# A change to a kernel

A Trainium2 kernel in raw Bass. Each change is traced through the code before it is run; then its result is given, and at the end why.

## The inputs

From the reference program:

~~~python
D_MODEL = 1024
BATCH = 1
SEQ = 256
DEPTH = 2
GRID_W = 64
HEAD_DIM = 64
A_Q_HEADS = 8
A_KV_HEADS = 2
A_GROUP = A_Q_HEADS // A_KV_HEADS
B_HEADS = 4
B_V_DIM = 2 * HEAD_DIM
A_WIDTH = A_Q_HEADS * HEAD_DIM
B_WIDTH = B_HEADS * B_V_DIM
A_Q_COLS = A_Q_HEADS * HEAD_DIM
A_KV_COLS = A_KV_HEADS * HEAD_DIM
B_QK_COLS = 2 * B_HEADS * HEAD_DIM
B_V_COLS = B_HEADS * B_V_DIM
IN_COLS = A_Q_COLS + 2 * A_KV_COLS + 2 * B_QK_COLS + B_V_COLS
N_BRANCH = 2
D_FF = 2816
Q_BLOCK = 128
ROPE_THETA = 10000.0
ROPE_AXIS_DIM = HEAD_DIM // 2
N_ADA = 9
EPS = 1e-6
CTX_LEN = 256
MIX_HALF = D_MODEL // 2
RET_HEADS = 4
RET_DV = MIX_HALF // RET_HEADS
RET_DK = RET_DV // 2
RET_DECAY_BASE = 5
GLA_HEADS = 4
GLA_DV = MIX_HALF // GLA_HEADS
GLA_DK = GLA_DV // 2
GLA_GATE_RANK = 16
GLA_GATE_TAU = 16.0
SCAN_CHUNK = 64
RET_QK = RET_HEADS * RET_DK
RET_V = RET_HEADS * RET_DV
GLA_QK = GLA_HEADS * GLA_DK
GLA_V = GLA_HEADS * GLA_DV
ATT_HEAD_DIM = 64
ATT_Q_HEADS = D_MODEL // ATT_HEAD_DIM
def setup_inputs(seed=0):
    out = dict(first_inputs(seed))
    for name, value in second_inputs(seed + 1).items():
        if name != "x":
            out[name + "_2"] = value
    return out
def setup_inputs(seed=0):
    import zlib
    import numpy as np
    out = dict(_drawn_inputs(seed))
    spreads = {}
    factors = {'ada_b': 4.479,
     'norm_g': 7.278,
     'qk_g': 8.0,
     'lam_p': 8.0,
     'subln_g': 8.0,
     'b_gate': 24.742,
     'final_g': 2.777,
     'ev_gla_gk_b_2': 8.0,
     'ev_gla_norm_g_2': 91.068,
     'od_sink_2': 34.157,
     'ev_ret_theta_2': 6.468}
    for name, (base, spread) in spreads.items():
        noise = np.random.default_rng([zlib.crc32(name.encode()), seed]).standard_normal(out[name].shape)
        drawn = base * np.exp(spread * noise) if base else spread * noise
        out[name] = __import__('jax').numpy.asarray(drawn.astype(out[name].dtype))
    for name, factor in factors.items():
        out[name] = (out[name] * factor).astype(out[name].dtype)
    return out
~~~

## The kernel

This version passes the check below. Parts that the changes do not touch are left out, as marked.

~~~python
from contextlib import ExitStack
import numpy as np
import concourse.bass as bass
from concourse import mybir
F32 = mybir.dt.float32
F32R = mybir.dt.float32r
ALU = mybir.AluOpType
ACT = mybir.ActivationFunctionType
AX_X = mybir.AxisListType.X
P = 128
T = 256
D = 1024
# ... lines 13 to 73 left out
        self.sem, self.name, self.book, self.count = sem, name, book, 0
    def next(self, key):
        self.count += 1
        self.book[self.name, key] = self.count
        return 1
# ... lines 79 to 82 left out
    def at(self, key):
        if self.book["known"]:
            return self.book[self.name, key]
        return 1
def program(nc, A, out_ap, book):
    ctx = ExitStack()
    with ctx:
# ... lines 90 to 97 left out
        def signal(name):
            return Signal(sem(name), name, book)
# ... lines 100 to 115 left out
        arena = sb("arena", [P, 47 * 256])
# ... lines 117 to 122 left out
        R, Y = banks8[:, 0:4, :], banks8[:, 4:8, :]
# ... lines 124 to 132 left out
        def part(at, blocks, width=T):
# ... lines 134 to 168 left out
        stat = ecol[:, 80:160]
# ... lines 170 to 172 left out
        row_sum, row_rs, row_room = stat[:, 8:10], stat[:, 10:12], stat[:, 12:14]
# ... lines 174 to 197 left out
        NMOD = len(mods)
        first_vectors = (ada(0, 1), ada(0, 0))
        for i, vec in enumerate(first_vectors):
            mod_col[vec[5]] = NMOD + i
# ... lines 202 to 232 left out
        }
        for name, like in (("F1", "F0"), ("F2", "F0"), ("F3", "F0"), ("in1", "in0"), ("gate1", "gate0"), ("M0", "Mc")):
            STEPS[name] = STEPS[like]
        turn_at, step_n = {}, 0
        for name in ("F0", "in0", "gate0", "F1", "F2", "in1", "gate1", "F3", "evc", "evoc", "evx", "evox", "Mc", "M0", "M1"):
            for w, k in enumerate(STEPS[name]):
                if name[0] in "FM" and (step_n + k) // 8 > step_n // 8:
                    turn_at[name, w] = (step_n + k) // 8 - 1
                step_n += k
        assert step_n == 8 * NMOD
        turn_at["F1", 1], turn_at["F3", 1] = gate_vectors
        EVEN_TURNS = {"c": {7: even0, 10: even0 + 1}, "x": {8: even0 + 2, 10: even0 + 3}}
        def turn_banks(name, w):
            return R[:, 2:4, :] if w > (27 if name[0] == "F" else 23) else Y[:, 2:4, :]
        PHASES = [("F0", 33), ("in0", 9), ("gate0", 8), ("out0", 8), ("F1", 33),
                  ("F2", 33), ("in1", 9), ("gate1", 8), ("out1", 8), ("F3", 33),
                  ("evc", 12), ("evoc", 4), ("evx", 12), ("evox", 4), ("Mc", 32), ("M0", 32),
                  ("odc", 2), ("odx", 6), ("odo", 4), ("M1", 32)]
        first, n = {}, 0
        for name, k in PHASES:
            first[name] = n
            n += k
        NCH = n
        chunk_landed = [sem(f"chunk_landed{i}") for i in range(RING)]
        hi_done, lo_done, chunk_used = sem("hi_done"), sem("lo_done"), sem("chunk_used")
        mod_landed = [sem("mod_landed0"), sem("mod_landed1")]
        start_landed = [sem(f"start_landed{c}") for c in range(8)]
        ident_landed = sem("ident_landed")
        mod_step = sem("mod_step")
        mod_turned = sem("mod_turned")
        mod_taken = sem("mod_taken")
        param_landed, small_landed, base_landed = sem("param_landed"), sem("small_landed"), sem("base_landed")
        c_landed = sem("c_landed")
        table_landed = signal("table_landed")
        x_landed, ctx_landed = sem("x_landed"), sem("ctx_landed")
        first_step = [sem("first_step0"), sem("first_step1")]
        row_squared = sem("row_squared")
        lrw_landed = signal("lrw_landed")
        out_landed = sem("out_landed")
        gain_landed = sem("gain_landed")
# ... lines 273 to 278 stand in the diff
        act_chain, dve_chain, pe_chain = sem("act_chain"), sem("dve_chain"), sem("pe_chain")
        START = 1
        nparam = 16 * (len(wide_rows) + 4)
        hidp = hid[:].rearrange("p s f t -> p (s f) t")
        words = lambda ap: ap.rearrange("p b t -> p (b t)")
        rstd = hid[:, 2, 1, :]
        EVEN = {
            "proj": part(0, 24), "vtok": part(24, 8),
            "lrw": words(part(32, 2)).rearrange("p (k n) -> p k n", k=8),
            "gkw": arena[0:64, 34 * 256:35 * 256],
            "eb": [words(part(32, 1)), plain_rows[:, 2048:2304]], "ei": [words(part(33, 1)), plain_rows[:, 2304:2560]],
            "kt": [part(34 + i, 2, P) for i in range(2)],
            "la": words(part(37, 4)).rearrange("p (d t f) -> p d t f", d=2, t=2),
            "fin": words(part(41, 4)).rearrange("p (u e) -> p u e", u=8),
            "ke": [words(part(45 + i, 1)) for i in range(2)],
            "sm": [words(hidp[:, 2 * i:2 * i + 2, :]) for i in range(2)],
            "sq": words(hidp[:, 4:6, :]), "lr": hidp[0:64, 4, :],
            "sp": [words(part(4 + 2 * i, 2)).rearrange("p (c e) -> p c e", c=4) for i in range(2)],
            "qd": [part(16, 2), part(18, 2), plain_hs[:, 10:12, :]],
            "ki": [nraw[:, 6 + i, :] for i in range(2)],
        }
        ODD = {
            "q": part(0, 8), "k": part(8, 2, 512), "kdup": part(16, 4, 512),
            "vtok": part(12, 4), "p": [part(28 + 4 * i, 2, 512) for i in range(2)],
            "pt": [part(36 + 4 * i, 4) for i in range(2)],
        }
        one_block = lambda at: part(at, 1)[:, 0, :]
        beside_even = (part(24, 8), one_block(45), one_block(46), Y[:, 2, 0:T], Y[:, 3, 0:T])
        beside_mlp = (plain_xs[:], rstd, hid[:, 2, 0, :],
                      Y[:, 1, 0:T], Y[:, 0, 0:T])
        STATS = {"n6": beside_even, "lc0": beside_even, "lx0": beside_mlp, "lc1": beside_mlp,
                 "lx2": (nraw[:], one_block(40), one_block(41), R[:, 2, 0:T], one_block(42)),
                 "lx1": (part(24, 8), one_block(32), one_block(33), Y[:, 2, 0:T], Y[:, 3, 0:T])}
        alone = (nraw[:], rstd, hid[:, 2, 0, :], R[:, 1, 0:T], R[:, 0, 0:T])
        stats_of = lambda key: STATS.get(key, alone)
        PAIRED = ("n1", "n2", "n3", "n4", "n5")
        JOINED = ("n1", "n3", "n4")
        SINGLE = ("F0", ("in", 0), "F1", "F2", ("in", 1), "F3", "odx", "M1")
        FINE = ("n1", "n2", "n3", "n4", "n5", "lx2", "lx3")
        four_sum, shifted_sum, mean_square = R[:, 1, 0:T], R[:, 0, 0:T], hid[:, 0, 0, :]
        final_neg, final_part, final_sq, final_rs, final_t = (stat[:, 20 + 2 * i:22 + 2 * i] for i in range(5))
# ... lines 320 to 422 left out
                low = A["ev_w_in_2"][0].rearrange("(k p) n -> p k n", p=P)
                sp.dma_start(e["lrw"][:, :, 0:16], low[:, :, 3072:3088]).then_inc(key.sem, key.dma((which, 0)))
                sp.dma_start(e["lrw"][:, :, 16:48], low[:, :, 3072:3104]).then_inc(key.sem, key.dma((which, 1)))
                for d in range(2):
                    sp.dma_start(e["gkw"][32 * d:32 * d + 16, :], A["ev_gla_gk_w_2"][0, d]).then_inc(key.sem, key.dma((which, 2 + 2 * d)))
                    sp.dma_start(e["gkw"][32 * d + 16:32 * d + 17, :], A["ev_gla_gk_b_2"][0, d:d + 1, :]) \
                        .then_inc(key.sem, key.dma((which, 3 + 2 * d)))
            sp.wait_ge(start_landed[1], 16)
            ffn("F0", 0, 0)
            table_load(0, (act_out.sem, act_out.at("cact")))
            mixer(0)
            ffn("F1", 0, 1)
            ffn("F2", 1, 0)
            mixer(1)
            ffn("F3", 1, 1)
            ev = A["ev_w_in_2"][0]
            for c in range(12):
                if c == RING + 1:
                    even_small("c")
                load(first["evc"] + c, cols(ev, EVEN_ORDER[c]))
            linear("evoc", A["ev_w_out_2"][0], 4)
            even_small("x")
            for c in range(12):
                load(first["evx"] + c, cols(ev, EVEN_ORDER[c]))
            linear("evox", A["ev_w_out_2"][0], 4)
            mlp("Mc", 0)
            mlp("M0", 0)
            table_load(1, (chunk_used, first["M0"] + 27))
            linear("odc", A["od_w_qkv_2"][0], 2, 4)
            for c in range(6):
                load(first["odx"] + c, cols(A["od_w_qkv_2"][0], OD_ORDER[c]))
            linear("odo", A["od_w_out_2"][0], 4)
            mlp("M1", 1)
            for i, (a, lo, n) in enumerate(((0, 0, 1024), (1, 0, 512), (1, 512, 512))):
                sp.wait_ge(dve_out.sem, dve_out.at(("out", i)))
                sp.dma_start(out_ap[0, a * P:(a + 1) * P, lo:lo + n], words(part(4 * a, 4))[:, lo:lo + n]).then_inc(out_landed, 16)
            sp.wait_ge(out_landed, 48)
        @block.gpsimd
        def _(pool):
            def quarters(w, l, v):
# ... lines 463 to 469 stand in the diff
                                   A["ctx_2"].rearrange("b (a p) d -> p (b a) d", p=P)).then_inc(ctx_landed, 16)
                for q, src in enumerate(quarters(*mods[m][0:3])):
                    c = 4 * m + q
                    if c >= 2:
                        pool.wait_ge(mod_step, 2 * (c - 1))
                    pool.dma_start(modw[:, c % 2, :].rearrange("p (a b) -> p a b", a=2), src).then_inc(mod_landed[c % 2], 16)
        @block.tensor
        def _(pe):
            mm = nc.tensor.matmul
            fences = [0]
            def fence(last):
                fences[0] += 1
                last.then_inc(pe_chain, 1)
                pe.wait_ge(pe_chain, fences[0])
            def product(out, w, rhs, s, first_mm, last_mm):
                hi = whi[:, s, w:w + P]
                lo = wlo[:, s, w:w + P]
                xh, xl = rhs
                mm(out, hi, xh, start=first_mm, stop=False, skip_group_check=True)
                mm(out, hi, xl, start=False, stop=False, skip_group_check=True)
                return mm(out, lo, xh, start=False, stop=last_mm, skip_group_check=True)
            def wide_product(out, w, pair, s, first_mm, last_mm):
                hi = whi[:, s, w:w + P]
                lo = wlo[:, s, w:w + P]
                mm(out, hi, pair.rearrange("p a t -> p (a t)"), start=first_mm, stop=False, skip_group_check=True)
                return mm(out[:, 0:T], lo, pair[:, 0, :], start=False, stop=last_mm, skip_group_check=True)
            def split_wait(key, q=3):
                pe.wait_ge(x_split.sem, x_split.at((key, q)))
            def first_chunk(n, bank, key, before_last=None):
                pe.wait_ge(lo_done, START + n + 1)
                for k in range(8):
                    if k == 6 and before_last is not None:
                        before_last()
                    if k == 0 and key in SINGLE:
                        split_wait(key, "first")
                    elif k % 2 == 0 or k == 1 and key in SINGLE:
                        split_wait(key, k // 2)
                    for f in range(2):
                        last = product(bank[:, f * T:f * T + T], k * 256 + f * P,
# ... lines 509 to 746 left out
            def mixer(l):
# ... lines 748 to 772 left out
                def turn(s):
                    pa, pd = prob(s)
                    pe.wait_ge(dve_out.sem, dve_out.at(("prob", l, s)))
                    if s >= 1:
                        pe.wait_ge(drained.sem, drained.at(("pt", l, s - 1)))
# ... lines 778 to 782 left out
                    last.then_inc(pe_out.sem, pe_out.next(("pt", l, s)))
                def values(hp):
                    pe.wait_ge(drained.sem, drained.at(("pt", l, 2 * hp + 1)))
                    if hp >= 1:
                        pe.wait_ge(drained.sem, drained.at(("pv", l, hp - 1)))
# ... lines 788 to 797 left out
                for c in range(9):
                    if c == 8:
# ... lines 800 to 802 left out
                        pe.wait_ge(drained.sem, drained.at(("in", l, 6)))
                    elif c >= 3:
                        pe.wait_ge(drained.sem, drained.at(("in", l, c - 3)))
# ... lines 806 to 829 left out
                pe.wait_ge(drained.sem, drained.at(("in", l, 8)))
# ... lines 831 to 835 left out
                for g in range(8):
# ... lines 837 to 840 left out
                    if g >= 1:
                        pe.wait_ge(drained.sem, drained.at(("gate", l, g - 1)))
# ... lines 843 to 851 left out
                for c in range(4):
                    branch = c // 2
                    if c == 1:
                        pe.wait_ge(drained.sem, drained.at(("gate", l, 7)))
                        pe.wait_ge(drained.sem, drained.at(("pv", l, 3)))
# ... lines 857 to 886 left out
            def even(which):
# ... lines 888 to 893 left out
                for c in range(12):
                    if c >= 3:
                        pe.wait_ge(drained.sem, drained.at(("ev", which, c - 3)))
# ... lines 897 to 926 left out
                pe.wait_ge(drained.sem, drained.at(("ev", which, 11)))
# ... lines 928 to 955 left out
                def states(u):
                    kind, blk, b = u // 4, (u // 2) % 2, u % 2
                    pe.wait_ge(drained.sem, drained.at(("ke", which, u)))
# ... lines 959 to 998 left out
                for u in range(8):
# ... lines 1000 to 1005 left out
                    if 4 <= u + 2 < 8:
                        pe.wait_ge(drained.sem, drained.at(("ke", which, u)))
# ... lines 1008 to 1019 left out
            def odd():
                O = ODD
# ... lines 1022 to 1027 left out
                def rot(c):
                    pe.wait_ge(drained.sem, drained.at(("od", c)))
                    bank = Y[:, (c + 1) % 2 if c == 0 else c % 2, :]
                    if c == 0:
                        for f in range(2):
                            last = mm(bank[:, f * T:(f + 1) * T], K("rot"), O["k"][:, f, 0:T], start=True, stop=True)
                    else:
                        if c >= 4:
                            pe.wait_ge(dve_out.sem, dve_out.at(("odrope", c - 2)))
                        elif c == 3:
                            pe.wait_ge(dve_out.sem, dve_out.at(("odrope", 0)))
                        last = mm(bank, K("rot"), words(O["q"][:, 2 * c - 4:2 * c - 2, :]), start=True, stop=True)
                    last.then_inc(pe_out.sem, pe_out.next(("odrot", c)))
                first_chunk(n, R[:, 2, :], "odx")
                for c in range(1, 6):
                    if c >= 2:
                        pe.wait_ge(drained.sem, drained.at(("od", c - 2)))
                    if c == 1:
                        token_chunk(n + c, R[:, 3, :])
                    else:
                        up_chunk(n + c, R[:, 2 + c % 2, :])
                    if c == 1:
                        rot(0)
                    if c == 3:
                        rot(2)
                    if c == 4:
                        pe.wait_ge(dve_out.sem, dve_out.at(("odrope", 0)))
                        pe.wait_ge(drained.sem, drained.at("odc"))
                        for g in range(4):
                            last = mm(R[:, g, :] if g < 2 else Y[:, g, :], K("sel_even" if g % 2 == 0 else "sel_odd"),
                                      O["k"][:, g // 2, :], start=True, stop=True)
                        last.then_inc(pe_out.sem, pe_out.next("odkdup"))
                        rot(3)
                    if c == 5:
                        rot(4)
                pe.wait_ge(act_out.sem, act_out.at("odkdup"))
                def scores(s):
                    p, qt = s // 2, s % 2
                    if s >= 2:
                        pe.wait_ge(act_out.sem, act_out.at(("odexp", s - 2)))
                    for e in range(2):
                        last = mm(R[:, 2 * (s % 2) + e, :], O["q"][64 * e:64 * e + 64, p, qt * P:(qt + 1) * P],
# ... lines 1070 to 1085 stand in the diff
                        pe.wait_ge(drained.sem, drained.at(("odo", p - 2)))
                    for kt in range(4):
                        for e in range(2):
                            last = mm(Y[64 * e:64 * e + 64, p % 2, qt * P:(qt + 1) * P], O["vtok"][:, kt, 64 * (p // 2):64 * (p // 2) + 64],
                                      O["pt"][s % 2][:, kt, e * P:(e + 1) * P], start=kt == 0, stop=kt == 3, skip_group_check=True)
                    last.then_inc(pe_out.sem, pe_out.next(("odpv", s)))
                pe.wait_ge(dve_out.sem, dve_out.at(("odrope", 2)))
                scores(0)
                rot(5)
                scores(1)
                for s in range(16):
                    if s == 2:
                        pe.wait_ge(dve_out.sem, dve_out.at(("odrope", 3)))
                    if s + 2 < 16:
                        scores(s + 2)
                    turn(s)
                    if s >= 1:
                        values(s - 1)
                values(15)
                n = first["odo"]
                def four():
                    pe.wait_ge(dve_out.sem, dve_out.at(("lx2", "joined four")))
                    mm(four_sum, ones, nraw[:, 6, :], start=True, stop=True).then_inc(pe_out.sem, pe_out.next(("lx2", "four")))
                first_chunk(n, Y[:, 0, :], "odo")
                for c in range(1, 4):
                    up_chunk(n + c, Y[:, c, :], four if c == 2 else None)
                pe.wait_ge(dve_out.sem, dve_out.at(("lx2", "joined")))
                mm(shifted_sum, ones, nraw[:, 0, :], start=True, stop=False, skip_group_check=True)
                mean = stats_of("lx2")[3]
                for k in range(4, 8):
                    if k != 5:
                        pe.wait_ge(dve_out.sem, dve_out.at(("lx2", "res", {4: 2, 6: 6, 7: 3}[k])))
                    last = mm(mean, ones, resx[:, k, :], start=k == 4, stop=k == 7, skip_group_check=True)
                last.then_inc(pe_out.sem, pe_out.next(("lx2", "mean")))
                for k in (6, 7):
                    pe.wait_ge(act_out.sem, act_out.at(("lx2", "sq", 6 if k == 6 else 3)))
                    last = mm(shifted_sum, ones, nraw[:, k, :], start=False, stop=k == 7, skip_group_check=True)
                last.then_inc(pe_out.sem, pe_out.next(("lx2", "sum")))
                keep_warm(R[:, 3, :], 16)
            ffn("F0")
# ... lines 1126 to 1143 left out
        def _(act):
# ... lines 1145 to 1150 left out
            def done(ins, key):
                ins.then_inc(act_out.sem, act_out.next(key))
            def conv(n):
# ... lines 1154 to 1159 left out
                for h in range(2):
                    nc.scalar.copy(halves(whi[:, s, :], n, h, True), halves(stage[:, s, :], n, h)).then_inc(hi_done, 1)
            def hidden_hi(name, j, slot):
                done(nc.scalar.copy(hidden(name, j)[:, :, 0, :], hid[:, slot, :, :]), ("hi", name, j))
            def ffn(name):
                n = first[name]
                conv(n + 2)
                for w in range(1, 24):
# ... lines 1168 to 1170 left out
                    if w % 2 == 1 and j < PAIRS:
                        if j >= 2:
                            act.wait_ge(dve_out.sem, dve_out.at(("lo", name, j - 2)))
                        done(nc.scalar.copy(hid[:, j % 2, :, :], R[:, 0:2, T:2 * T]), ("gate", name, j))
                    elif w % 2 == 0:
                        if j >= 2:
                            act.wait_ge(dve_out.sem, dve_out.at(("gated", name, j - 2)))
                        done(nc.scalar.copy(hid[:, 2, :, :], R[:, 2:4, T:2 * T]), ("up", name, j - 1))
# ... lines 1179 to 1186 left out
                for w in range(24, 33):
# ... lines 1188 to 1190 left out
                    if w == 24 and name == "F0":
                        act.wait_ge(base_landed, 16)
                        act.wait_ge(dve_out.sem, dve_out.at("lamdot"))
                        done(f(stat[:, 0:4], stat[:, 0:4], ACT.Exp), "lamexp")
# ... lines 1195 to 1198 left out
            def mlp(name):
                n = first[name]
                conv(n + 2)
                for w in range(1, 32):
                    j = w - 1
                    h = hid[:, j % 3, :, :]
                    if j < UPS:
# ... lines 1206 to 1208 left out
                        done(nc.scalar.copy(h, R[:, 2 * (j % 2):2 * (j % 2) + 2, T:2 * T]), ("up", name, j))
# ... lines 1210 to 1237 left out
            def split_hi(key, blocks=KB, at=0, src=None, q=0):
                src = nraw if src is None else src
                for h in range(blocks // 2):
                    act.wait_ge(dve_out.sem, dve_out.at((key, "n", q + h)))
                    done(nc.scalar.copy(xhi[:, at + 2 * h:at + 2 * h + 2, :], src[:, 2 * h:2 * h + 2, :]), (key, "xhi", q + h))
# ... lines 1243 to 1284 left out
            def take_rows(s, res):
                act.wait_ge(pe_out.sem, pe_out.at(("turned", s)))
                done(nc.scalar.copy(res[:].rearrange("p b t -> p (b t)").rearrange("p (b t) -> p b t", b=4), Y[:]), ("turned", s))
# ... lines 1288 to 1306 left out
            def mixer(l):
# ... lines 1308 to 1313 left out
                def exps(s):
# ... lines 1315 to 1317 left out
                    for h in range(2):
                        f(pa[:, h, :], score_banks(s, 0)[:, h, :], ACT.Exp, scale=SCALE,
                          bias=stat[:, o + 4 + h:o + 5 + h], accum_out=stat[:, o + 8 + h:o + 9 + h])
                    for h in range(2):
                        last = f(pd[:, h, :], pd[:, h, :], ACT.Exp, scale=SCALE,
                                 bias=stat[:, o + 6 + h:o + 7 + h], accum_out=stat[:, o + 10 + h:o + 11 + h])
                    done(last, ("exp", l, s))
                for c in range(9):
# ... lines 1326 to 1331 left out
                    if c >= 7:
                        last = nc.scalar.copy(part(37, 2, 512)[:, :, (c - 7) * 256:(c - 6) * 256], bank.rearrange("p (t f) -> p t f", t=2))
                    else:
                        last = nc.scalar.copy(words(proj[:, 2 * c:2 * c + 2, :]), bank)
                    last.then_inc(drained.sem, drained.next(("in", l, c)))
                    if c == 2:
                        nc.scalar.preload_act_table_set(LN_EXP)
                        act.wait_ge(drained.sem, drained.at(("in", l, 2)))
# ... lines 1340 to 1345 left out
                    if c == 6:
                        act.wait_ge(pe_out.sem, pe_out.at(("kdup", l)))
                        done(nc.scalar.copy(words(part(34, 2)), R[:, 3, :]), ("kdup", l))
                act.wait_ge(pe_out.sem, pe_out.at(("vtok", l)))
                done(nc.scalar.copy(words(part(36, 1)), Y[:, 3, 0:T]), ("vtok", l))
                def take_pt(s):
                    qt = s % 2
                    act.wait_ge(pe_out.sem, pe_out.at(("pt", l, s)))
                    if s >= 2 and qt == 0:
                        act.wait_ge(pe_out.sem, pe_out.at(("pv", l, s // 2 - 1)))
                    nc.scalar.copy(pt_a[:, :, qt * P:(qt + 1) * P], Y[:, 2, :].rearrange("p (a q) -> p a q", a=4))
                    nc.scalar.copy(pt_d[:, :, qt * P:(qt + 1) * P], Y[:, 3, 0:T].rearrange("p (a q) -> p a q", a=2)) \
                        .then_inc(drained.sem, drained.next(("pt", l, s)))
                def take_pv(hp):
                    act.wait_ge(pe_out.sem, pe_out.at(("pv", l, hp)))
                    nc.scalar.copy(proj[:, 14 + hp, :], R[:, 1, T:2 * T]) \
                        .then_inc(drained.sem, drained.next(("pv", l, hp)))
                    done(nc.scalar.copy(branch_hi[:, hp, :], R[:, 1, 0:T]), (("branch_a", l), "xhi", hp))
                def tanh(g):
# ... lines 1365 to 1368 left out
                    last.then_inc(drained.sem, drained.next(("gate", l, g)))
# ... lines 1370 to 1382 left out
                act.wait_ge(drained.sem, drained.at(("pv", l, 3)))
# ... lines 1384 to 1402 left out
            def even(which):
# ... lines 1404 to 1407 left out
                def exps(u):
# ... lines 1409 to 1420 left out
                    done(nc.scalar.copy(stat[:, 4 * (u % 4):4 * (u % 4) + 4], ends), ("ee", which, u))
                for c in range(12):
# ... lines 1423 to 1429 left out
                    nc.scalar.copy(to, R[:, c % 3, :]) \
                        .then_inc(drained.sem, drained.next(("ev", which, c)))
                    if c == (0 if which == "c" else 2):
                        squares(other, other_res, lambda h: (other, "res" if which == "c" else "centered", h))
                    if c == 1:
                        act.wait_ge(pe_out.sem, pe_out.at(("lr", which)))
                        act.wait_ge(dve_out.sem, dve_out.at(("lr_ones", which)))
                        nc.scalar.copy(E["lr"][0:16, :], R[0:16, 3, 0:T])
                        done(nc.scalar.copy(E["lr"][32:48, :], R[32:48, 3, 0:T]), ("lr", which))
# ... lines 1439 to 1447 left out
                    if c == 9:
                        act.wait_ge(drained.sem, drained.at(("ev", which, 9)))
# ... lines 1450 to 1455 left out
                def take_ke(u):
                    act.wait_ge(pe_out.sem, pe_out.at(("ke", which, u)))
                    nc.scalar.copy(words(E["kt"][u % 2]), R[:, 0, T:2 * T]).then_inc(drained.sem, drained.next(("ke", which, u)))
# ... lines 1459 to 1467 left out
                def first_state(u):
                    order = scan_order(u % 2)
                    act.wait_ge(pe_out.sem, pe_out.at(("kv", which, u)))
                    done(nc.scalar.copy(E["sp"][u % 2][:, order[1], :], kv_out(order[0])), ("state", which, u))
# ... lines 1472 to 1476 left out
                        exps(u + 2)
                    if which == "c":
                        first_state(u)
                    if u >= 2 and u % 2 == 0:
                        norm_squares((u - 2) // 2)
                norm_squares(3)
                split_hi(("evo", which), 6)
                norm_root(3)
                split_hi(("evo", which), 2, 6, nraw[:, 6:8, :], 3)
                n = first["evo" + which]
                for c in range(4):
                    conv(n + c + 2)
                act.wait_ge(chunk_used, n + 4)
                split_hi(("ev", "x") if which == "c" else "Mc")
            def odd():
                O = ODD
                n = first["odc"]
                nc.scalar.preload_act_table_set(LN_EXP)
                for c in range(2):
                    conv(n + c + 2)
                    act.wait_ge(chunk_used, n + c + 1)
                    dst = O["k"][:, :, T:2 * T] if c == 0 else O["vtok"][:, 2:4, :]
                    last = nc.scalar.copy(dst, R[:, c, :].rearrange("p (f t) -> p f t", f=2))
                    if c == 0:
                        squares("lx1", resx, lambda h: ("lx1", "centered", h), load=False)
                last.then_inc(drained.sem, drained.next("odc"))
                root("lx1", eps5)
                shifted_hi("odx", lambda k: ec("shift", k, 1))
                n = first["odx"]
                for c in range(6):
                    conv(n + c + 2)
                    act.wait_ge(chunk_used, n + c + 1)
                    dst = O["q"][:, 2 * c - 4:2 * c - 2, :] if c >= 2 else O["k"][:, :, 0:T] if c == 0 else O["vtok"][:, 0:2, :]
                    nc.scalar.copy(dst, R[:, 2 + c % 2, :].rearrange("p (f t) -> p f t", f=2)) \
                        .then_inc(drained.sem, drained.next(("od", c)))
                    if c == 4:
                        act.wait_ge(pe_out.sem, pe_out.at("odkdup"))
                        nc.scalar.copy(O["kdup"][:, 0:2, :], R[:, 0:2, :])
                        done(nc.scalar.copy(O["kdup"][:, 2:4, :], Y[:, 2:4, :]), "odkdup")
# ... lines 1516 to 1521 stand in the diff
                    for e in range(2):
                        last = f(stat[:, o + 8 + e:o + 9 + e], ec("sink", 2 * (s // 2) + e, 1), ACT.Exp, scale=-1.0,
# ... lines 1524 to 1535 stand in the diff
                exps(0)
                for s in range(16):
                    if s + 1 < 16:
                        exps(s + 1)
                    take(s)
                    if s >= 2 and s % 2 == 0:
                        take_o((s - 2) // 2)
                take_o(7)
                act.wait_ge(drained.sem, drained.at(("odo", 7)))
                act.wait_ge(chunk_used, first["odx"] + 6)
                for h in range(4):
                    done(nc.scalar.copy(xhi[:, 2 * h:2 * h + 2, :], O["q"][:, 2 * h:2 * h + 2, :]), ("odo", "xhi", h))
                n = first["odo"]
                for c in range(4):
                    conv(n + c + 2)
            shifted_hi("F0", lambda k: mc(("ada", 0, 0), k))
            ffn("F0")
            rms("n1", ("in", 0), 0, 1)
            take_rows(1, resc)
            mixer(0)
            rms("n2", "F1", 0, 2)
            ffn("F1")
            rms("n3", "F2", 1, 0)
            ffn("F2")
            rms("n4", ("in", 1), 1, 1)
            mixer(1)
            rms("n5", "F3", 1, 2)
            ffn("F3")
            even("c")
            even("x")
            mlp("Mc")
            mlp("M0")
            odd()
            squares("lx2", resx, lambda h: ("lx2", "shifted") if h < 2 else ("lx2", "res", h))
            act.wait_ge(pe_out.sem, pe_out.at(("lx2", "mean")))
            done(f(mean_square, stats_of("lx2")[3], ACT.Square, scale=1.0 / 32.0), ("lx2", "msq"))
            root("lx2", eps5)
            shifted_hi("M1", lambda k: ec("shift", k, 1))
            mlp("M1")
# ... lines 1575 to 1585 left out
        def _(dve):
# ... lines 1587 to 1592 left out
            def done(ins, key):
                ins.then_inc(dve_out.sem, dve_out.next(key))
# ... lines 1595 to 1782 left out
            def take_root(key, eps):
# ... lines 1784 to 1794 left out
                done(v.memset(stat[:, 60:61], 0.0), (key, "rooted"))
# ... lines 1796 to 1899 left out
            v.memset(stat[:, 72:73], 0.0).then_inc(lo_done, START)
# ... lines 1901 to 1905 left out
            done(v.memset(stat[:, 61:62], 0.0), "row_rs")
# ... lines 1907 to 1911 left out
            def lam_dots():
# ... lines 1913 to 1916 left out
                link(v.tensor_reduce(stat[:, 0:4], prod, AX_X, ALU.add))
                v.tensor_scalar(ec("sink"), small[:, 0:16], -1.0, None, ALU.mult)
                done(v.tensor_copy(ec("theta"), small[:, 16:24]), "lamdot")
            def scalars():
                dve.wait_ge(act_out.sem, act_out.at("lamexp"))
                e = stat[:, 0:4].rearrange("p (l a) -> p l a", a=2)
                link(v.tensor_tensor(stat[:, 4:6], e[:, :, 1], e[:, :, 0], ALU.subtract))
                for l in range(2):
                    lam_init = 0.8 - 0.6 * float(np.exp(-0.3 * l))
                    v.tensor_scalar(ec("neglam", l, 1), stat[:, 4 + l:5 + l], -lam_init, None, ALU.add)
# ... lines 1927 to 1933 left out
            def mixer(l):
# ... lines 1935 to 1947 left out
                def maxima(s):
# ... lines 1949 to 1953 left out
                    v.tensor_reduce(stat[:, o:o + 2], score_banks(s, 0), AX_X, ALU.max)
                    if s >= 2:
                        dve.wait_ge(pe_out.sem, pe_out.at(("pt", l, s - 2)))
                    link(v.scalar_tensor_tensor(out=pd, in0=dist[:, qt, :].unsqueeze(1).to_broadcast([P, 2, T]), scalar=-slope / SCALE,
                                                in1=score_banks(s, 1), op0=ALU.mult, op1=ALU.add))
                    link(v.tensor_reduce(stat[:, o + 2:o + 4], pd, AX_X, ALU.max))
                    done(v.tensor_scalar(stat[:, o + 4:o + 8], stat[:, o:o + 4], -SCALE, None, ALU.mult), ("max", l, s))
                def normalise(s):
                    pa, pd = prob(s)
                    o = 20 * (s % 2)
                    dve.wait_ge(act_out.sem, act_out.at(("exp", l, s)))
                    link(v.reciprocal(stat[:, o + 12:o + 16], stat[:, o + 8:o + 12]))
                    m0 = (s // 2) % 2
                    m1 = 1 - m0
                    link(v.tensor_scalar(stat[:, o + 14 + m1:o + 15 + m1], stat[:, o + 14 + m1:o + 15 + m1], ec("neglam", l, 1), None, ALU.mult))
                    v.tensor_scalar(pd[:, m0, :], pd[:, m0, :], stat[:, o + 14 + m0:o + 15 + m0], None, ALU.mult).then_inc(dve_chain, 1)
                    links[0] += 1
                    for h in range(2):
                        v.tensor_scalar(pa[:, h, :], pa[:, h, :], stat[:, o + 12 + h:o + 13 + h], None, ALU.mult)
                    dve.wait_ge(dve_chain, links[0])
                    done(v.scalar_tensor_tensor(out=pd[:, m0, :], in0=pd[:, m1, :], scalar=stat[:, o + 14 + m1:o + 15 + m1],
                                                in1=pd[:, m0, :], op0=ALU.mult, op1=ALU.add), ("prob", l, s))
# ... lines 1976 to 1992 left out
                normalise(0)
# ... lines 1994 to 1998 left out
                for g in range(7):
# ... lines 2000 to 2004 left out
                    normalise(g + 1)
# ... lines 2006 to 2054 left out
            def even(which, res):
# ... lines 2056 to 2060 left out
                def decay(u):
                    return stat[:, 4 * (u % 4):4 * (u % 4) + 4]
# ... lines 2063 to 2118 left out
                def scan(u):
# ... lines 2120 to 2132 left out
                    done(v.memset(stat[:, 63:64], 0.0), ("scan", which, u))
# ... lines 2134 to 2155 left out
                if which == "c":
                    done(v.memset(stat[:, 66:67], 0.0), ("even_free", "x"))
# ... lines 2158 to 2168 left out
            def odd():
                O = ODD
                n = first["odc"]
                own(("lx1", "res", 3))
                join("lx1", "joined mean", resx)
                ln_center("lx1", resx)
                conv(n + 2)
                dve.wait_ge(act_out.sem, act_out.at(("lx1", "sq", 3)))
                join("lx1", "joined", stats_of("lx1")[0])
                conv(n + 3, (0,))
                dve.wait_ge(chunk_used, n + 2)
                ln_columns(0, 1, "odx", 1, 1, 0)
                ln_split("lx1", resx, "odx")
                conv(n + 3, (1,))
                n = first["odx"]
                dve.wait_ge(table_landed.sem, table_landed.at(1))
                cos, sin = cos_sin[:, 0, :], cos_sin[:, 1, :]
                def rotate(c):
                    if c in (4, 5):
                        own(("odrope", {4: 0, 5: 2}[c]))
                    x = O["q"][:, 2 * c - 4:2 * c - 2, :] if c >= 2 else O["k"][:, :, 0:T]
                    rope(("odrope", c), ("odrot", c), x, Y[:, (c + 1) % 2 if c == 0 else c % 2, :], hid[:, (0, 0, 1, 2, 0, 1)[c], :, :], 2, cos, sin)
                for c in range(6):
                    conv(n + c + 2)
                    if c == 0:
                        normal_residual("lx1", resx, 0, 1)
                    if c == 2:
                        rotate(0)
                    if c == 4:
                        rotate(2)
                    if c == 5:
                        rotate(3)
                window = qk_table
                def maxima(s):
                    o = 20 * (s % 2)
                    p, qt = s // 2, s % 2
                    dve.wait_ge(pe_out.sem, pe_out.at(("ods", s)))
                    far = slice((1 - qt) * P, (2 - qt) * P)
                    scores = R[:, 2 * (s % 2):2 * (s % 2) + 2, :]
                    link(v.tensor_tensor(scores[:, :, far], scores[:, :, far], window[:, qt, far].unsqueeze(1).to_broadcast([P, 2, P]), ALU.add))
                    link(v.tensor_reduce(stat[:, o:o + 2], scores, AX_X, ALU.max))
                    done(v.scalar_tensor_tensor(out=stat[:, o + 2:o + 4], in0=stat[:, o:o + 2], scalar=-SCALE, in1=ec("sink", 2 * p, 2),
                                                op0=ALU.mult, op1=ALU.min), ("odmax", s))
                def normalise(s):
# ... lines 2213 to 2230 stand in the diff
                for b in range(4):
                    if b < 3:
                        conv(n + b + 2)
                    if b == 2:
                        dve.wait_ge(pe_out.sem, pe_out.at(("lx2", "four")))
                        done(v.scalar_tensor_tensor(out=resx[:], in0=wide(four_sum), scalar=-1.0 / (4 * P), in1=resx[:],
                                                    op0=ALU.mult, op1=ALU.add), ("lx2", "shifted"))
                        own(("lx2", "shifted"))
                    if b == 3:
                        dve.wait_ge(act_out.sem, act_out.at(("lx2", "sq", 2)))
                        link(v.tensor_tensor(nraw[:, 0:2, :], nraw[:, 0:2, :], nraw[:, 2:4, :], ALU.add))
                        link(v.tensor_tensor(nraw[:, 0:2, :], nraw[:, 0:2, :], nraw[:, 4:6, :], ALU.add))
                        done(v.tensor_tensor(nraw[:, 0, :], nraw[:, 0, :], nraw[:, 1, :], ALU.add), ("lx2", "joined"))
                        ln_columns(1, 0, "M1", 1, 1, 3)
                    dve.wait_ge(chunk_used, n + b + 1)
                    residual_bank("lx2", resx, lambda k: mc(("mod", 1, 2, 1), k), b)
                    if b == 1:
                        own(("lx2", "res", 1))
                        link(v.tensor_tensor(nraw[:, 6:8, :], resx[:, 0:2, :], resx[:, 2:4, :], ALU.add))
                        done(v.tensor_tensor(nraw[:, 6, :], nraw[:, 6, :], nraw[:, 7, :], ALU.add), ("lx2", "joined four"))
                dve.wait_ge(pe_out.sem, pe_out.at(("lx2", "sum")))
                dve.wait_ge(act_out.sem, act_out.at(("lx2", "msq")))
                done(v.tensor_tensor(stats_of("lx2")[4], shifted_sum, mean_square, ALU.subtract), ("lx2", "vsum"))
                def center(h):
                    x = resx[:, 2 * h:2 * h + 2, :]
                    return v.scalar_tensor_tensor(out=x, in0=wide(stats_of("lx2")[3], 2), scalar=-1.0 / D, in1=x, op0=ALU.mult, op1=ALU.add)
                own(("lx2", "res", 3))
                center(0)
                center(1)
                own(("lx2", "vsum"))
                ln_split("lx2", resx, "M1", lambda h: link(center(h)) if h >= 2 else None)
                conv(n + 5)
            for h in range(2):
                link(first_vector(0, h))
            done(v.scalar_tensor_tensor(out=ec("scale"), in0=mc(("ada", 0, 1), 0, 8), scalar=1.0, in1=pc("norm_g", 0, 8),
                                        op0=ALU.add, op1=ALU.mult), "first_scale")
            for q in range(4):
                first_steps(1, q)
            conv(0)
            done(first_vector(1, 0), ("first_shift", 0))
# ... lines 2271 to 2284 left out
            done(v.memset(stat[:, 67:68], 0.0), ("even_free", "c"))
# ... lines 2286 to 2336 left out
~~~

## The check

Each version is built for the chip and then run in the instruction-level simulator with its race detector on. The run must end, and the outputs must be finite and agree with the reference within bounds. A version can fail by a data race, a semaphore race, a deadlock, NaN or inf, wrong values, a read of memory that it has not written, or a refusal by the build. The simulator fills memory that was never written with NaN and refuses most reads of bytes that still belong to an earlier tile.

## Change 1, to the kernel above

~~~diff
--- before.py
+++ after.py
@@ -273,6 +273,7 @@
         pe_out = signal("pe_out")
         act_out = signal("act_out")
         dve_out = signal("dve_out")
+        pool_out = signal("pool_out")
         x_split = signal("x_split")
         drained = signal("drained")
         drained_v = signal("drained_v")
@@ -463,7 +464,17 @@
                 return [w[l].rearrange("(k p) n -> p k n", p=P)[:, 2 * q:2 * q + 2, v * 1024:(v + 1) * 1024] for q in range(4)]
             for c, src in enumerate(quarters(*first_vectors[0][0:3]) + quarters(*first_vectors[1][0:3])):
                 pool.dma_start(quarter(c).rearrange("p (a b) -> p a b", a=2), src).then_inc(start_landed[c], 16)
+            def normalise(s):
+                o = 20 * (s % 2)
+                pool.wait_ge(dve_out.sem, dve_out.at(("odshare", s)))
+                for e in range(2):
+                    p = ODD["p"][s % 2][:, e, :]
+                    last = nc.gpsimd.tensor_scalar(p, p, stat[:, o + 12 + e:o + 13 + e], None, ALU.mult)
+                last.then_inc(pool_out.sem, pool_out.next(("odprob", s)))
             for m in range(NMOD):
+                if m == NMOD - 1:
+                    for s in range(16):
+                        normalise(s)
                 if m == 0:
                     pool.wait_ge(pe_out.sem, pe_out.at(("rows1", 1)))
                     pool.dma_start(arena[:, 2048:4096].rearrange("p (a d) -> p a d", a=2),
@@ -1070,16 +1081,18 @@
                                   O["kdup"][64 * e:64 * e + 64, p // 2, :], start=True, stop=True)
                     last.then_inc(pe_out.sem, pe_out.next(("ods", s)))
                 def turn(s):
-                    pe.wait_ge(dve_out.sem, dve_out.at(("odprob", s)))
+                    pe.wait_ge(pool_out.sem, pool_out.at(("odprob", s)))
                     for e in range(2):
                         if s >= 1:
-                            pe.wait_ge(drained.sem, drained.at(("odpt", s - 1, e)))
+                            taker = drained_v if e else drained
+                            pe.wait_ge(taker.sem, taker.at(("odpt", s - 1, e)))
                         for kt in range(4):
                             last = transpose(Y[:, 2 + e, kt * P:(kt + 1) * P], O["p"][s % 2][:, e, kt * P:(kt + 1) * P])
                         last.then_inc(pe_out.sem, pe_out.next(("odpt", s, e)))
                 def values(s):
                     p, qt = s // 2, s % 2
-                    pe.wait_ge(drained.sem, drained.at(("odpt", s, 1)))
+                    pe.wait_ge(drained.sem, drained.at(("odpt", s, 0)))
+                    pe.wait_ge(drained_v.sem, drained_v.at(("odpt", s, 1)))
                     if qt == 0 and p < 2:
                         pe.wait_ge(dve_out.sem, dve_out.at(("odrope", 4 + p)))
                     if qt == 0 and p >= 2:
@@ -1516,6 +1529,8 @@
                 def exps(s):
                     o = 20 * (s % 2)
                     act.wait_ge(dve_out.sem, dve_out.at(("odmax", s)))
+                    if s >= 2:
+                        act.wait_ge(pe_out.sem, pe_out.at(("odpt", s - 2, 1)))
                     for e in range(2):
                         f(O["p"][s % 2][:, e, :], R[:, 2 * (s % 2) + e, :], ACT.Exp, scale=SCALE,
                           bias=stat[:, o + 2 + e:o + 3 + e], accum_out=stat[:, o + 6 + e:o + 7 + e])
@@ -1524,12 +1539,11 @@
                                  bias=stat[:, o + 2 + e:o + 3 + e])
                     done(last, ("odexp", s))
                 def take(s):
-                    for e in range(2):
-                        act.wait_ge(pe_out.sem, pe_out.at(("odpt", s, e)))
-                        if s >= 2 and e == 0:
-                            act.wait_ge(pe_out.sem, pe_out.at(("odpv", s - 2)))
-                        nc.scalar.copy(O["pt"][s % 2][:, :, e * P:(e + 1) * P], Y[:, 2 + e, :].rearrange("p (a q) -> p a q", a=4)) \
-                            .then_inc(drained.sem, drained.next(("odpt", s, e)))
+                    act.wait_ge(pe_out.sem, pe_out.at(("odpt", s, 0)))
+                    if s >= 2:
+                        act.wait_ge(pe_out.sem, pe_out.at(("odpv", s - 2)))
+                    nc.scalar.copy(O["pt"][s % 2][:, :, 0:P], Y[:, 2, :].rearrange("p (a q) -> p a q", a=4)) \
+                        .then_inc(drained.sem, drained.next(("odpt", s, 0)))
                 def take_o(p):
                     act.wait_ge(pe_out.sem, pe_out.at(("odpv", 2 * p + 1)))
                     nc.scalar.copy(O["q"][:, p, :], Y[:, p % 2, 0:T]).then_inc(drained.sem, drained.next(("odo", p)))
@@ -2213,18 +2227,27 @@
                     o = 20 * (s % 2)
                     dve.wait_ge(act_out.sem, act_out.at(("odexp", s)))
                     link(v.tensor_tensor(stat[:, o + 10:o + 12], stat[:, o + 6:o + 8], stat[:, o + 8:o + 10], ALU.add))
+                    if s >= 2:
+                        dve.wait_ge(pool_out.sem, pool_out.at(("odprob", s - 2)))
                     link(v.reciprocal(stat[:, o + 12:o + 14], stat[:, o + 10:o + 12]))
-                    for e in range(2):
-                        last = v.tensor_scalar(O["p"][s % 2][:, e, :], O["p"][s % 2][:, e, :], stat[:, o + 12 + e:o + 13 + e], None, ALU.mult)
-                    done(last, ("odprob", s))
+                    done(v.memset(stat[:, 64:65], 0.0), ("odshare", s))
+                def take_second(s):
+                    dve.wait_ge(pe_out.sem, pe_out.at(("odpt", s, 1)))
+                    if s >= 2:
+                        dve.wait_ge(pe_out.sem, pe_out.at(("odpv", s - 2)))
+                    v.tensor_copy(O["pt"][s % 2][:, :, P:2 * P], Y[:, 3, :].rearrange("p (a q) -> p a q", a=4)) \
+                        .then_inc(drained_v.sem, drained_v.next(("odpt", s, 1)))
                 maxima(0)
                 rotate(4)
                 for s in range(16):
                     if s + 1 < 16:
                         maxima(s + 1)
                     normalise(s)
+                    if s >= 1:
+                        take_second(s - 1)
                     if s == 0:
                         rotate(5)
+                take_second(15)
                 split_lo("odo", src=O["q"])
                 alpha(resx)
                 n = first["odo"]
~~~

### Trace

1. Hunks in order.
   - A new Signal `pool_out` is created.
   - The gpsimd block gains `normalise(s)`. It scales `ODD["p"][s % 2]` by `stat[:, o+12+e]`, and runs for s=0..15 before the mod DMAs of `m == NMOD - 1`.
   - PE `turn` waits on `pool_out` instead of `dve_out`, and its e=1 drain wait moves to `drained_v`. `values` waits on both drains.
   - ACT `exps` gains a wait on `("odpt", s-2, 1)`. ACT `take` copies only Y bank 2 into the first half of `pt`.
   - DVE `normalise` loses the scaling and gains a wait on `pool_out` (s-2) and a memset of `stat[:, 64:65]` carrying `odshare`. `take_second` copies Y bank 3 into the second half of `pt`, one trip late, with a last call for 15.

2. Signal counts. `next` numbers keys in trace order, and `at` reads the book once known. `pool_out` is incremented only by Pool: odprob 0..15 get values 1..16. `drained_v` already exists; the new increments are made on DVE in program order, for s=0..15. Any other users would be in left-out lines. `drained` loses its e=1 keys, and the printed waits that named them, in `turn` and `values`, were both changed. No printed stale key remains.

3. Operand legality. `nc.gpsimd.tensor_scalar(p, p, stat[...], None, ALU.mult)` works on `part(28 + 4 * i, 2, 512)` of the SBUF arena and a [P,1] SBUF scalar. The Trainium skill's PSUM page bars GpSimd from PSUM; no operand here is in PSUM. `take_second` reads Y bank 3 on VectorE, which may read PSUM, and writes SBUF. All legal.

4. Does Pool read p and the share after they are written? ACT's `exps(s)` ends in `odexp`. DVE waits for it, adds, links, takes the reciprocal inside `link`, and only then issues the memset with `odshare`. The body of `link` is left out; in its printed uses it orders dependent DVE operations. With the reciprocal completed first, `odshare` covers both p and `stat[o+12:o+14]`. For s=0, o=0, columns 12..13; for s=1, o=20, columns 32..33. The increment sits on Pool's e=1 instruction only. Each Q7 core takes its share of e=0 before e=1, and completion needs all eight cores, so e=0 is finished too. The Q7 stale-read warning concerns partitions written by another core; here each instruction reads its own partitions, in separate halves.

5. Reuse of the share. At s=2 DVE rewrites columns 12..13, after waiting `odprob` 0. At s=15 it waits for `odprob` 13. Columns o+6..o+9 are rewritten by `exps(s+2)`, which waits for `odmax(s+2)`, issued on DVE after `normalise(s)` has read them under `link`. Closed.

6. Reuse of p. `exps(2)` overwrites `p[0]`, once read and written by Pool and read by the transposes. The new wait on `("odpt", 0, 1)` covers the PE reads, and PE had waited on `odprob` 0, so Pool is covered through it. `exps(15)` waits for `("odpt", 13, 1)`. The added wait replaces what `take` used to give for e=1.

7. PSUM banks. `turn(s)` writes Y bank 2 after `drained ("odpt", s-1, 0)` and bank 3 after `drained_v ("odpt", s-1, 1)`. ACT reads bank 2 and DVE bank 3, different banks, so they may overlap. Before turn 0, bank 3 was read by ACT's odkdup copy, for which PE waits before `scores`. After turn 15, `up_chunk(n + 3, Y[:, 3, :])` follows `values(15)`, which waited for both drains. The rotations use Y banks 0 and 1. No overlap.

8. The pt halves. ACT writes columns 0:P and DVE P:2P; both wait `odpv(s-2)` for s>=2, and `values(s)` waits for both. The first writes of 0 and 1 follow odpt on PE, which lies after the earlier phases' PE work. Blocks 40..42 serve lx2 later, behind PE's `values(15)` and the odo chunks. Closed by those waits.

9. Does the ring of waits close on itself? Trip s on PE: `scores(s+2)` needs `odexp(s)`, which needs `odmax(s)` and `odpt(s-2,1)`, an earlier PE trip. `turn(s)` needs Pool s, which needs DVE `normalise(s)`; DVE arrives there after `maxima(s+1)`, whose scores PE issued in trip s-1, and after `take_second(s-2)`, which needs `odpt(s-2,1)` and `odpv(s-4)`. Turn's e=1 needs `take_second(s-1)`, which needs `odpt(s-1,1)` and `odpv(s-3)`. Turn's e=0 needs `take(s-1)`, which follows `exps(s)`. ACT's `take_o` at trip s needs `odpv(s-1)`, issued by PE at the end of trip s with nothing later from ACT. At s=0 turn skips drains; rotate(5) needs rot(5), issued before `scores(1)`. At the end `take_second(15)` needs turn(15) and `odpv(13)`, and frees `values(15)`. No cycle.

10. Pool's queue position: can it reach `normalise(0)`, and does anything before the end of `odd` need the last mod? Let L = NMOD-1. Before L, the last DMA has c = 4L-1 and waits `mod_step` for 2(c-1) = 8L-4. Steps run in the listed phases, ending "Mc", "M0", "M1", with none in odc, odx or odo. So the steps before M1 must be between 8L-4 and 8L, and M1 must hold 8 to 12. The total is 8·NMOD, so M1 with exactly 8 fits. `STEPS["M1"]` is left out. The printed uses fit: odo already uses `mc(("mod", 1, 2, 1))` and `ln_columns(1, 0, "M1", ...)` before M1, so those vectors must be turned by then; a gate for the MLP's own residual could be the sole vector left for M1. Nothing printed contradicts this. After `normalise(15)` Pool issues the four quarters, and M1's steps wait for their landing.

11. Space and arithmetic. No buffer is added, and one semaphore is. Column 64 of stat lies inside 80 and apart from o..o+13; the printed marker columns are 60, 61, 63, 66, 67 and 72. Each p is multiplied once by its reciprocal, as before.

12. Weighing. The riskiest new access is Pool's in-place scaling of p, ordered by `odshare` before, by `odprob` to PE, and by the new ACT wait on `odpt(s-2,1)`. The residual risk is a hang if M1 does not own the whole last mod, which the unseen step table decides. The printed lines show no fault, so a pass is forecast.

Verdict before the run: it passes the check (chance of passing: 79 in 100).

### Result

The version passed the check. It also gave the right result on a Trainium2 chip.

## Why change 1 passed

A near version failed with a data race:

~~~text
RaceCondition: Single-core race (core 0)
WRITE(arena) without proper synchronization with prior op READ(arena) which is PE instruction #11807, but this WRITE is only synchronized with PE instructions through #11806.
Prior Instruction I-13873 :  PE Matmult out=[dt.float32@banks8_set+3584:[[4096, 128], [1, 128]]] in=[dt.float32@base_set:[[1672, 128], [1, 128]], dt.float32@arena_set+7680:[[12032, 128], [1, 128]]] start_tensor_calc=True stop_tensor_calc=True is_transpose=True tile_size=(128, 128) tile_position=(0, 0) 
[cut]
~~~

From that version to this one:

~~~diff
--- before.py
+++ after.py
@@ -1530,4 +1530,6 @@
                     o = 20 * (s % 2)
                     act.wait_ge(dve_out.sem, dve_out.at(("odmax", s)))
+                    if s >= 2:
+                        act.wait_ge(pe_out.sem, pe_out.at(("odpt", s - 2, 1)))
                     for e in range(2):
                         f(O["p"][s % 2][:, e, :], R[:, 2 * (s % 2) + e, :], ACT.Exp, scale=SCALE,
~~~

The easiest place to break was reuse of the probability tile `O["p"][s % 2]`. PE transposes it in two halves in `turn(s)`, and `exps(s + 2)` writes it again.

Of the `odpt` keys, ACT's `take` now waits only for `("odpt", s, 0)`, because DVE's `take_second` took over the e=1 bank. `odmax` does not help: PE issues `scores(s + 2)` before `turn(s)`. The new wait in `exps`, `pe_out.at(("odpt", s - 2, 1))`, covers both halves, and PE's earlier wait on `odprob` carries Pool's in-place scaling with it.

The near version lacks that wait. Its message names a PE transpose reading `arena_set+7680`. 7680 / 256 is block 30, the start of e=1 in `part(28, 2, 512)`, that is `p[0]`. Its output `banks8_set+3584` is 7 * 512, which is `Y[:, 3, :]`. This is the e=1, kt=0 transpose, PE #11807. The write was ordered only through #11806, the last e=0 transpose, exactly what `take` waits for. The writer is not named; it is likely ACT's Exp in `exps(s + 2)`.

The deciding rule comes from code and message: a write that reuses a half of `p` must follow the completion of the earlier transposes that read that half.

The trace in hindsight. Step 6 decided it: it named the new `exps` wait as replacing "what `take` used to give for e=1", and the near version's race confirms that loss. Steps 4, 5, 7 and 8 closed the share, the PSUM banks and the `pt` halves from printed lines, with the body of `link` taken from its uses.

Step 10 rested on left-out lines: `STEPS["M1"]` is not printed, and M1 owning the last modulation vector was a guess. Its arithmetic holds (8L-4 to 8L steps before M1, 8 to 12 in M1). The clean run settles that Pool's late queue position causes no hang. Step 4 took the body of `link` from its uses, and step 2 left open whether `drained_v` had other users; the run found no fault in either.

To carry over. When draining one half of a double-buffered tile's transposes moves to another engine, check what the remaining waits of the engine that rewrites the source tile still prove. It must know the last reader of each half to be complete before it writes that half again; here the one wait on `("odpt", s - 2, 1)` covers both halves.
